# A change to a kernel

A Trainium2 kernel in raw Bass. Each change is traced through the code before it is run; then its result is given, and at the end why.

## The inputs

From the reference program:

~~~python
D_MODEL = 1024
BATCH = 1
SEQ = 1024
DEPTH = 2
N_A = DEPTH // 2
N_B = DEPTH - N_A
EPS = 1e-6
NH_A = 4
DV_A = D_MODEL // NH_A
DQK_A = DV_A // 2
CHUNK = 64
GATE_CAP = 15.0
QK_W = NH_A * DQK_A
V_W = NH_A * DV_A
IN_A = 2 * QK_W + 2 * V_W + 2 * NH_A
NH_B = 16
KVH_B = 2
GRP_B = NH_B // KVH_B
DH_B = 64
WINDOW = 128
BLK = WINDOW
D_FF = ((8 * D_MODEL // 3 + 255) // 256) * 256
kernel_name = "yoco_mlstm_swa_sink_hybrid"
_drawn_inputs = setup_inputs
def setup_inputs(seed: int = 0) -> dict:
    key = jax.random.key(seed)
    ks = jax.random.split(key, 24)
    f32 = jnp.float32
    nrm = lambda k, shape, scale: jax.random.normal(k, shape, f32) * scale
    b_i = nrm(ks[4], (N_A, NH_A), 0.1)
    b_f = 3.0 + nrm(ks[5], (N_A, NH_A), 0.5)
    return {
        "x": nrm(ks[0], (BATCH, SEQ, D_MODEL), 1.0),
        "a_norm": 1.0 + nrm(ks[1], (N_A, D_MODEL), 0.02),
        "a_w_in": nrm(ks[2], (N_A, D_MODEL, IN_A), D_MODEL ** -0.5),
        "a_b_gates": jnp.concatenate([b_i, b_f], axis=-1),
        "a_head_norm": 1.0 + nrm(ks[3], (N_A, V_W), 0.02),
        "a_w_out": nrm(ks[6], (N_A, V_W, D_MODEL), V_W ** -0.5),
        "kv_norm": 1.0 + nrm(ks[7], (D_MODEL,), 0.02),
        "w_kv": nrm(ks[8], (D_MODEL, 2 * KVH_B * DH_B), D_MODEL ** -0.5),
        "b_kv": nrm(ks[9], (2 * KVH_B * DH_B,), 0.02),
        "b_norm": 1.0 + nrm(ks[10], (N_B, D_MODEL), 0.02),
        "b_w_q": nrm(ks[11], (N_B, D_MODEL, NH_B * DH_B), D_MODEL ** -0.5),
        "b_b_q": nrm(ks[12], (N_B, NH_B * DH_B), 0.02),
        "b_sinks": nrm(ks[13], (N_B, NH_B), 0.5),
        "b_w_out": nrm(ks[14], (N_B, NH_B * DH_B, D_MODEL), (NH_B * DH_B) ** -0.5),
        "b_b_out": nrm(ks[15], (N_B, D_MODEL), 0.02),
        "ffn_norm": 1.0 + nrm(ks[16], (DEPTH, D_MODEL), 0.02),
        "w_gate_up": nrm(ks[17], (DEPTH, D_MODEL, 2 * D_FF), D_MODEL ** -0.5),
        "w_down": nrm(ks[18], (DEPTH, D_FF, D_MODEL), D_FF ** -0.5),
        "final_norm": 1.0 + nrm(ks[19], (D_MODEL,), 0.02),
    }
def setup_inputs(seed=0):
    import zlib
    import numpy as np
    out = dict(_drawn_inputs(seed))
    spreads = {}
    factors = {'a_head_norm': 5.13,
     'kv_norm': 8.0,
     'b_kv': 25.358,
     'b_norm': 8.0,
     'b_b_q': 8.0,
     'b_sinks': 64.0,
     'b_b_out': 26.237,
     'ffn_norm': 3.032,
     'final_norm': 8.04}
    for name, (base, spread) in spreads.items():
        noise = np.random.default_rng([zlib.crc32(name.encode()), seed]).standard_normal(out[name].shape)
        drawn = base * np.exp(spread * noise) if base else spread * noise
        out[name] = __import__('jax').numpy.asarray(drawn.astype(out[name].dtype))
    for name, factor in factors.items():
        out[name] = (out[name] * factor).astype(out[name].dtype)
    return out
~~~

## The kernel

This version passes the check below. Parts that the changes do not touch are left out, as marked.

~~~python
from contextlib import ExitStack
import concourse.bass as bass
from concourse import mybir
F32 = mybir.dt.float32
F32R = mybir.dt.float32r
U32 = mybir.dt.uint32
ALU = mybir.AluOpType
ACT = mybir.ActivationFunctionType
AX_X = mybir.AxisListType.X
P = 128
EPS = 1e-6
GATE_CAP = 15.0
NH_A = 4
NH_B = 16
DH_B = 64
RAW = 3
RING = 6
# ... lines 18 to 23 stand in the diff
BANK_4567 = {4: 1, 5: 1, 6: 1, 7: 1}
BANK_45 = {4: 1, 5: 1}
BANK_67 = {6: 1, 7: 1}
NORM = {0: 4, 1: 4, 2: 4, 3: 4}
# ... lines 28 to 30 left out
    for stage in stages:
# ... lines 32 to 34 left out
class BankUses:
    def __init__(self):
        self.before = [0] * 8
# ... lines 38 to 43 left out
    def stage(self, uses):
        base = {b: self.so_far(b) for b in uses}
        for b, n in uses.items():
            self.before[b] += n
        return base
# ... lines 49 to 55 left out
NQ = 7
# ... lines 57 to 64 left out
        self.index, self.layer, self.part, self.number, self.slot = index, layer, part, number, slot
# ... lines 66 to 75 left out
        self.rows = ()
class Unit:
    def __init__(self, base, turn=0):
        if isinstance(turn, int):
# ... lines 80 to 86 stand in the diff
        return Unit(self.base + k, self.turn)
def yoco_kernel(nc, x, a_norm, a_w_in, a_b_gates, a_head_norm, a_w_out, kv_norm, w_kv, b_kv,
                b_norm, b_w_q, b_b_q, b_sinks, b_w_out, b_b_out, ffn_norm, w_gate_up, w_down,
                final_norm, out):
    _, S, D = x.shape
    KT = D // P
    TT = S // P
# ... lines 94 to 96 left out
    DV = D // NH_A
    DQK = DV // 2
    assert S == 1024 and D == 1024 and DQK == P and FT % 2 == 0 and TT == 8 and KT == 8
    QK_SCALE = float(DQK) ** -0.5
# ... lines 101 to 112 stand in the diff
    items, rows, runs, run_rows = [], [], [[], []], [[], []]
    preps, load_at = [[], []], {}
    for l in range(2):
        def add_item(kind, width):
            it = Item(len(items), kind, l, width)
            items.append(it)
            runs[l].append(it)
            return it
        def add_row(part, number, slot):
            r = Resident(len(rows), l, part, number, slot)
# ... lines 123 to 192 left out
    def refill_needs(it, q):
        before = items[it.n - 1]
# ... lines 195 to 224 left out
    with ExitStack() as ctx:
        base = (nc.sbuf_base + 31) // 32 * 32
        KB = 1024
        TILE = 4 * KB
        o_xh, o_xl = base, base + 8 * TILE
        o_raw = o_xl + 8 * TILE
        o_ring = o_raw + RAW * TILE
        o_X = o_ring + 2 * RING * TILE
        o_R = o_X + 8 * TILE
        o_T = o_R + 8 * TILE
        o_C = o_T + 4 * TILE + 64
        def at(name, shape, off, dt=F32):
            return nc.alloc_sbuf_tensor_at(name, shape, dt, offset=off)
# ... lines 238 to 242 left out
        X = at("X", [P, TT, D], o_X)
        yT = at("yT", [P, KT, S], o_R)
# ... lines 245 to 297 left out
        qe = at("q_e_inter", [P, S], o_T + 2 * TILE)
        cols = at("gate_cols", [P, TT, 3, NH_A], o_T + 3 * TILE)
        decay = at("decay", [P, NH_A * TT], o_T + 3 * TILE + 512)
        hsq = at("h_sumsq", [P, 3, TT], o_T + 3 * TILE + 1024)
        dn = at("den", [P, TT, 3], o_T + 3 * TILE + 1280)
        hjunk = at("h_squares", [P, DV], o_T + 3 * TILE + 2048)
        G = at("gate_stack", [P, S], o_T)
        negm = at("neg_M", [NH_A, S], o_T + TILE)
        einter = at("e_inter", [NH_A, S], o_T + 2 * TILE)
        chunk_mask = at("chunk_mask", [NH_A, S], o)
# ... lines 308 to 317 stand in the diff
        key_lo = at("key_w_lo", [P, 1024], o_R + 7 * TILE, F32R)
        off = [o_C]
        def const(name, shape, dt=F32):
            n = 4
            for s in shape[1:]:
                n *= s
            t = at(name, shape, off[0], dt)
            off[0] += (n + 31) // 32 * 32
            assert off[0] <= nc.sbuf_usable_end
            return t
        ident = const("ident", [P, P])
        mask_neg = const("mask_neg", [P, P])
        keep_le = const("keep_le", [P, P])
        keepT_cur = const("keepT_cur", [P, P])
        keepT_prev = const("keepT_prev", [P, P])
        neghalf = const("neghalf", [P, TT])
        ssq = const("ssq", [P, TT])
        ms = const("ms", [P, TT])
        rstd = const("rstd", [P, TT])
        hn = const("head_norm", [P, KT])
        bgate = const("b_gates", [P, 2])
        mprev = const("m_prev", [NH_A, 3, TT])
        gcol = const("gain_cols", [P, 5, KT])
        bkv = const("b_kv", [P, 2])
# ... lines 342 to 348 stand in the diff
        raw_loaded = [sem(f"raw_loaded{r}") for r in range(RAW)]
        gate_w_cleared, gate_w_loaded = sem("gate_w_cleared"), sem("gate_w_loaded")
        unit_gained = sem("unit_gained")
        hi_ready, lo_ready = sem("hi_ready"), sem("lo_ready")
        unit_begun = sem("unit_begun")
        bank_full = [sem(f"bank_full{b}") for b in range(8)]
        bank_free = [sem(f"bank_free{b}") for b in range(8)]
# ... lines 356 to 363 left out
        ssum, hi_s, loA, loS = sem("stream_sums"), sem("stream_hi"), sem("stream_lo_plain"), sem("stream_lo_sums")
# ... lines 365 to 392 left out
        bout_loaded, bout_added = sem("bout_loaded"), sem("bout_added")
        scores_ready, probsT_ready, oT_ready = sem("scores_ready"), sem("probsT_ready"), sem("oT_ready")
        blank_set, sink_set, prev_copied, merged, negmax_ready = (
            sem("blank_set"), sem("sink_set"), sem("prev_copied"), sem("merged"), sem("negmax_ready"))
        probs_ready, rcp_ready, probs_scaled, pt_ready, oT_copied = (
            sem("probs_ready"), sem("rcp_ready"), sem("probs_scaled"), sem("pt_ready"), sem("oT_copied"))
# ... lines 399 to 411 left out
        def load_form(eng, r, q):
            if q == 0 and r.prep is None:
                done = 2 * r.number + (r.part == "down") + 1
                for b in range(3):
                    eng.wait_ge(head_stored[b], 16 * (3, 2, 2)[b] * done)
            if q == 0 and r.prep is not None:
                for b in range(2):
                    eng.wait_ge(prep_stored[b], staged(NQ * r.prep + NQ - 1, b))
            eng.dma_start(forms[:, r.slot, q].bitcast(F32), scr_w[r.layer, r.index % (4 + FP), q]).then_inc(row_in[q], 16)
# ... lines 421 to 470 left out
        def _(sp):
# ... lines 472 to 481 left out
            def load_head(h, turn, units=range(6)):
                first = [h * DQK, NH_A * DQK + h * DQK, 2 * NH_A * DQK + h * DV, 2 * NH_A * DQK + h * DV + P,
# ... lines 484 to 592 left out
            def store_prep(j, q):
                r, k = prep_rows[j], NQ * j + q
                sp.wait_ge(prep_lo, k + 1)
                sp.dma_start(scr_w[r.layer, r.index % (4 + FP), q], prep_out[k % 2][:].bitcast(F32)).then_inc(prep_stored[k % 2], 16)
# ... lines 597 to 610 left out
            def run(l):
# ... lines 612 to 614 left out
                for it in its:
# ... lines 616 to 619 left out
                    if i + 2 < len(its):
                        nxt = its[i + 2]
                        if i < 6 or i >= 8:
                            stream_used(it)
# ... lines 624 to 630 stand in the diff
                                    sp.wait_ge(y_stored[j], 32 * NH_A)
                            else:
                                sp.wait_ge(oT_stored, 32 * PAIRS)
                        if nxt.kind == "down":
# ... lines 635 to 695 left out
            sp.wait_ge(lo_ready, U_KV)
            sp.wait_ge(unit_begun, U_KV - 1)
# ... lines 698 to 706 left out
            for q in range(3, NQ):
                load_form(sp, out_rows[1], q)
# ... lines 709 to 711 left out
            for u in range(PAIRS):
                un = Unit(U_Q + u)
                raw_is_free(un)
                if u == 0:
                    sp.wait_ge(prod, NQ * last_of_run[0].n + un.raw + 1)
                dst = raw[:, un.raw, :].rearrange("p (k a d) -> p k a d", k=KT, a=2)
# ... lines 718 to 724 stand in the diff
            sp.wait_ge(oT_stored, 32 * 6)
            for i in range(2):
# ... lines 727 to 736 stand in the diff
        @block.gpsimd
        def _(pool):
            pool.memset(raw[:, 0, :], 0.0).then_inc(gate_w_cleared, 1)
            pool.memset(neghalf[:], -0.5).then_inc(const_step, 1)
            pool.memset(ident[:], 0.0).then_inc(const_step, 1)
            pool.memset(mask_neg[:], 0.0).then_inc(const_step, 1)
            for t in (keep_le, keepT_cur, keepT_prev):
# ... lines 744 to 761 left out
            def gain(u):
# ... lines 763 to 769 left out
                pool.tensor_tensor(v, v, g, ALU.mult).then_inc(unit_gained, 1)
# ... lines 771 to 791 left out
            def stream_sums(it, between=None):
# ... lines 793 to 796 left out
                if local(it) == 0:
                    pool.wait_ge(unit_begun, (U_KV, UNITS)[it.layer] - 1)
# ... lines 799 to 810 left out
            def stream_lo(it, q):
                m = mats[it.width]
                pool.wait_ge(hi_s, NQ * it.n + q + 1)
                pool.tensor_tensor(blocks(m[:, q, 1, :], it.width), stream_source(it, q),
                                   blocks(m[:, q, 0, :].bitcast(F32), it.width), ALU.subtract
                                   ).then_inc(loS, 4 if it.plain else 1)
# ... lines 817 to 895 left out
            pool.wait_ge(lo_ready, u3.n)
            pool.tensor_tensor(wl[:, u3.slot, :], raw[:, u3.raw, :], wh[:, u3.slot, :].bitcast(F32), ALU.subtract
                               ).then_inc(lo_ready, 1)
# ... lines 899 to 946 left out
            for q in SUM_A:
                stream_lo(items[0], q)
# ... lines 949 to 952 left out
            for j in range(1, 2 + PAIRS):
                gain(Unit(U_KV + j))
            pool.wait_ge(scores_ready, 1)
            pool.dma_start(bout[:], b_b_out[0, :].partition_broadcast(P)).then_inc(bout_loaded, 16)
# ... lines 957 to 963 stand in the diff
                stream_lo(runs[1][0], q)
            stream_sums(runs[1][1])
            run(1)
        @block.scalar
        def _(act):
            uses = BankUses()
            def write_hi(u):
# ... lines 971 to 977 stand in the diff
                if norm * TT + t:
                    act.wait_ge(ssq_ready, norm * TT + t)
                act.activation(junk[:], X[:, t, :], ACT.Square, accum_out=ssq[:, t:t + 1]).then_inc(ssq_ready, 1)
            def xt_hi(K, t):
                for j in range(2):
                    b = 2 * (t % 2) + j
                    act.wait_ge(bank_full[b], K[b] + t // 2 + 1)
                    act.activation(xh[:, 4 * j:4 * j + 4, t * P:(t + 1) * P],
                                   ps[:, b, :].rearrange("p (k n) -> p k n", k=4), ACT.Copy
# ... lines 987 to 1006 left out
            def stream_hi(it, q):
                if q in PLAIN_A or it.plain:
                    act.wait_ge(stream_loaded[stream_buffer(it)], stream_arrived[it.n])
                else:
                    act.wait_ge(ssum, 4 * it.n + (0, 1, 3, 3, 4)[SUM_A[q] + 1])
                if local(it):
                    act.wait_ge(prod, refill_needs(it, q))
                w = it.width
                act.activation(blocks(mats[w][:, q, 0, :], w), stream_source(it, q), ACT.Copy
                               ).then_inc(hi_s, 4 if it.plain and q == 3 else 1)
            def square_of(norm, i, t, e):
                act.wait_ge(ssq_ready, norm * TT + 2 * i + e)
                act.activation((junk_p if norm == 2 else junk_s)[:], X[:, t, :], ACT.Square,
                               accum_out=ssq[:, t:t + 1]).then_inc(ssq_ready, 1)
# ... lines 1021 to 1026 left out
            def x_form_hi(l, step, g):
# ... lines 1028 to 1033 left out
                if step == 6:
                    act.wait_ge(prod, NQ * runs[l][8].n + 4)
# ... lines 1036 to 1039 left out
                if g < 2 and step < 4:
                    act.wait_ge(prod, NQ * runs[l][7].n + q + 1)
                act.activation(quarter(g, q, 0), x_form_source(g, step), ACT.Copy).then_inc(done, 1)
# ... lines 1043 to 1048 left out
            def up_out(it, q):
# ... lines 1050 to 1056 left out
                if q == 0:
# ... lines 1058 to 1060 left out
                    act.activation(p11[:], ps[:, a, :], ACT.Copy).then_inc(u_act, 1)
                if q == 1:
# ... lines 1063 to 1065 left out
                    act.activation(p15[:], ps[:, c, :], ACT.Copy).then_inc(u_act, 1)
# ... lines 1067 to 1167 left out
            for half in range(2):
# ... lines 1169 to 1171 left out
                act.activation(ig[:, c], ps[0:NH_A, b, :], ACT.Tanh, scale=1.0 / GATE_CAP,
                               bias=bgate[0:NH_A, 1:2])
                act.activation(fg[:, c], ps[32:32 + NH_A, b, :], ACT.Tanh, scale=1.0 / GATE_CAP,
                               bias=bgate[32:32 + NH_A, 1:2]).then_inc(bank_free[b], 1)
# ... lines 1176 to 1190 left out
            def head(h, turn, first, last=False):
                un = [Unit(U_HEADS + j, turn) for j in range(6)]
# ... lines 1193 to 1206 left out
                for half in range(2):
                    act.wait_ge(bank_full[2 + half], K[2 + half] + 1)
# ... lines 1209 to 1213 left out
                def v_tiles(t0):
                    K = uses.stage(BANK_4567)
                    for t in range(t0, t0 + 4):
                        b = 4 + t % 4
                        act.wait_ge(bank_full[b], K[b] + 1)
                        act.activation(v1[:, t, 0:DV], ps[:, b, 0:DV], ACT.Copy).then_inc(bank_free[b], 1)
# ... lines 1220 to 1239 left out
                act.activation(flat, flat, ACT.Exp).then_inc(E_ready, 1)
# ... lines 1241 to 1245 left out
                def gate_sigmoid(j, half):
                    b_o = 2 * j + half
                    act.wait_ge(bank_full[b_o], Ko[j][b_o] + 1)
# ... lines 1249 to 1284 left out
            run(0)
            act.wait_ge(prod, NQ * (last_of_run[0].n + 1))
            for j in range(1, LEAD + 2):
# ... lines 1288 to 1336 stand in the diff
            uses = BankUses()
            def write_lo(u):
                if u.base >= UNITS:
                    return
                dve.wait_ge(hi_ready, u.n + 1)
                dve.tensor_tensor(unit_lo(u), unit_raw(u), unit_hi(u).bitcast(F32), ALU.subtract
                                  ).then_inc(lo_ready, 1)
            def mean_square(norm, t):
                dve.wait_ge(ssq_ready, norm * TT + t + 1)
                dve.tensor_scalar(ms[:, t:t + 1], ssq[:, t:t + 1], 1.0 / D, EPS, ALU.mult, ALU.add
# ... lines 1347 to 1376 left out
            def stream_lo(it, q):
                m = mats[it.width]
                if it.plain and q == 1:
                    dve.wait_ge(loS, 4 * it.n)
                dve.wait_ge(hi_s, NQ * it.n + (7 if it.plain and q == 3 else q + 1))
                dve.tensor_tensor(blocks(m[:, q, 1, :], it.width), stream_source(it, q),
                                  blocks(m[:, q, 0, :].bitcast(F32), it.width), ALU.subtract
                                  ).then_inc(loS if it.plain and q == 1 or not it.plain and q in SUM_A else loA,
                                             4 if it.plain and q == 1 else 1)
            def add_product(it, q):
# ... lines 1387 to 1390 left out
                if it.kind == "out" and it.rows[0].number == 0:
                    if l == 0:
                        dve.wait_ge(x_loaded[t], 32)
                    else:
                        dve.wait_ge(bout_added, TT)
# ... lines 1396 to 1401 left out
                before = x4_early[:, c] if it.n == 0 and q in (1, 6) else xv
                dve.tensor_tensor(xv, ps[:, s + BANK_OF[q], :], before, ALU.add).then_inc(d_add, 1)
# ... lines 1404 to 1619 left out
            def head(h, turn, first, last=False):
                un = [Unit(U_HEADS + j, turn) for j in range(6)]
# ... lines 1622 to 1624 left out
                Kq = uses.stage(BANK_01)
# ... lines 1626 to 1668 left out
                for j in range(2):
                    dve.wait_ge(bank_full[2 + j], K[2 + j] + 1)
# ... lines 1671 to 1674 left out
                for j in range(2):
                    dve.wait_ge(bank_full[j], Ks[j] + 1)
# ... lines 1677 to 1687 left out
                for c in range(TT):
# ... lines 1689 to 1694 left out
                    dve.wait_ge(bank_full[b], Ks[b] + i // 4 + 1)
# ... lines 1696 to 1701 left out
                    dve.reciprocal(dn[:, c, 2:3], dn[:, c, 1:2]).then_inc(den_ready, 1)
                    if c < TT - 1:
                        i = 2 * c + 1
                        b = 4 + i % 4
                        dve.wait_ge(bank_full[b], Ks[b] + i // 4 + 1)
# ... lines 1707 to 1709 left out
                        else:
                            dve.scalar_tensor_tensor(new, C[:, c % 2, 0:W1], decay[:, ds(h * TT + c, 1)],
                                                     ps[:, b, 0:W1], ALU.mult, ALU.add).then_inc(bank_free[b], 1)
# ... lines 1713 to 1717 left out
            dve.tensor_scalar(bq[:, 1, :], bq[:, 0, :], ATT_SCALE, None, ALU.mult).then_inc(bq_scaled, 1)
# ... lines 1719 to 1729 left out
            for half in range(2):
                dve.wait_ge(bank_full[half], K[half] + 1)
                dve.tensor_scalar(kTb[:, half * 512:half * 512 + 3 * P], ps[:, half, 0:3 * P], bkv[:, 0:1], None, ALU.add
                                  ).then_inc(bank_free[half], 1)
            dve.wait_ge(bank_full[2], K[2] + 1)
# ... lines 1735 to 1737 left out
            for j in range(3, LEAD + 2):
                write_lo(Unit(U_KV + j))
            K = uses.stage(BANK_45)
            for half in range(2):
                b = 4 + half
                dve.wait_ge(bank_full[b], K[b] + 1)
                dve.tensor_scalar(vT[:, half * 512:(half + 1) * 512], ps[:, b, :], bkv[:, 1:2], None, ALU.add
                                  ).then_inc(bank_free[b], 1)
            uses.stage(BANK_67)
            K = uses.stage(BANK_45)
            for j in range(2):
# ... lines 1749 to 1795 stand in the diff
            uses = BankUses()
            mm = nc.tensor.matmul
            after_pair = [False]
            def begin(first_matmul):
                first_matmul.then_inc(unit_begun, 2 if after_pair[0] else 1)
                after_pair[0] = False
            def three_passes(b, halves, ah, al, bh, bl, start, stop):
                c = [slice(half * 512, (half + 1) * 512) for half in range(2)]
                ms_ = [mm(ps[:, b + half, :], ah, t[:, c[half]], start=start and t is bh, stop=False)
                       for half in halves for t in (bh, bl)]
                ms_ += [mm(ps[:, b + half, :], al, bh[:, c[half]], start=False, stop=stop) for half in halves]
                if stop:
                    for half, m in zip(halves, ms_[-len(halves):]):
                        m.then_inc(bank_full[b + half], 1)
                return ms_[0]
            def columns(u, b0, K, between=None):
                pe.wait_ge(lo_ready, u.n + 1)
                for half in range(2):
                    pe.wait_ge(bank_free[b0 + half], K[b0 + half])
# ... lines 1815 to 1818 left out
            def column_step(u, b0, halves, k):
                w = slice(k * P, (k + 1) * P)
                m0 = three_passes(b0, halves, unit_hi(u)[:, w], unit_lo(u)[:, w],
                                  xh[:, k, :], xl[:, k, :], k == 0, k == KT - 1)
                if k == 0 and halves[0] == 0:
                    begin(m0)
            def x_transposes(norm, K, t):
                pe.wait_ge(xs_ready, norm * TT + t + 1)
                for j in range(2):
# ... lines 1828 to 1833 left out
                    m.then_inc(bank_full[b], 1)
            def end_of_norm(norm, Kn, u):
                K = uses.stage(BANK_45)
                for half in range(2):
                    if half == 0:
                        pe.wait_ge(lo_ready, u.n + 1)
# ... lines 1840 to 1848 left out
            def operands(it, q):
# ... lines 1850 to 1854 left out
                if it.opens_chunk:
                    pe.wait_ge(row_in[q], 16 * (it.rows[-1].index + 1))
# ... lines 1857 to 1859 left out
            def bank_is_read(it, q):
                before = items[it.n - 2] if local(it) >= 2 else None
                if OPENS[q] and before is not None:
                    if before.up:
                        pe.wait_ge(u_dve, 5 * up_no[before.n] + {0: 4, 1: 5 if before.plain else 3, 3: 1}[q])
                    else:
                        pe.wait_ge(d_add, NQ * down_no[before.n] + {0: 7, 1: 6, 3: 4}[q])
# ... lines 1867 to 1890 left out
            def plain_item(it):
# ... lines 1892 to 1895 left out
                def block_product(j, groups):
                    slot, block, bank = parts[j]
# ... lines 1898 to 1973 left out
            def head(h, turn, first):
                un = [Unit(U_HEADS + j, turn) for j in range(6)]
# ... lines 1976 to 2011 left out
                for c in range(TT):
                    t = slice(c * P, (c + 1) * P)
                    m = mm(ps[:, c // 4, (c % 4) * P:(c % 4 + 1) * P], kT[:, t], qT[:, t], start=True, stop=True)
                    if c % 4 == 3:
                        m.then_inc(bank_full[c // 4], 1)
                K = uses.stage(BANK_23)
                for c in range(TT):
                    b = 2 + c // 4
                    m = nc.tensor.transpose(ps[:, b, (c % 4) * P:(c % 4 + 1) * P], kT[:, c * P:(c + 1) * P], ident[:])
                    if c % 4 == 3:
                        m.then_inc(bank_full[b], 1)
# ... lines 2023 to 2026 left out
                def chunk(c):
# ... lines 2028 to 2042 left out
                    m.then_inc(bank_full[b], 1)
                    if c < TT - 1:
# ... lines 2045 to 2047 left out
                        mm(ps[:, b, 0:W1], kw[:, c, :], v1[:, c, :], start=True, stop=True
                           ).then_inc(bank_full[b], 1)
# ... lines 2050 to 2061 left out
            pe.wait_ge(lo_ready, key.n + 1)
            pe.wait_ge(d_add, NQ * down_no[last_of_run[0].n])
            pe.wait_ge(s_dve, 12)
            for k in range(KT):
# ... lines 2066 to 2072 left out
                for b in range(2):
                    m = mm(ps[:, b, 0:3 * P], al, xh[:, k, six[b]], start=False, stop=k == KT - 1)
                    if k == KT - 1:
                        m.then_inc(bank_full[b], 1)
# ... lines 2077 to 2086 left out
            m.then_inc(bank_full[2], 1)
# ... lines 2088 to 2092 left out
            def value_transposes(half):
                pe.wait_ge(bank_free[4 + half], K[4 + half])
                for c in range(4):
                    t = 4 * half + c
                    m = nc.tensor.transpose(ps[:, 4 + half, c * P:(c + 1) * P], vT[:, t * P:(t + 1) * P], ident[:])
                m.then_inc(bank_full[4 + half], 1)
            columns(Unit(U_Q), 6, K0, between=lambda i: value_transposes(i - 1) if i in (1, 2) else None)
            Kq = uses.stage({0: PAIRS - 1, 1: PAIRS - 1})
# ... lines 2101 to 2161 stand in the diff
def kernel(**inputs):
    import numpy as _np
    import concourse.bacc as _bacc
    from concourse import mybir as _mybir
# ... lines 2166 to 2177 left out
~~~

## The check

Each version is built for the chip and then run in the instruction-level simulator with its race detector on. The run must end, and the outputs must be finite and agree with the reference within bounds. A version can fail by a data race, a semaphore race, a deadlock, NaN or inf, wrong values, a read of memory that it has not written, or a refusal by the build. The simulator fills memory that was never written with NaN and refuses most reads of bytes that still belong to an earlier tile.

## Change 1, to the kernel above

~~~diff
--- before.py
+++ after.py
@@ -18,6 +18,9 @@
 LEAD = 4
 XS = 4
 NEG = -1e30
+FIRST_QUERY = 1 + 6 * NH_A + 2
+QUERY_SLOT = (2, 3, 4, 5, 0, 2, 3, 4)
+QUERY_AHEAD = 4
 BANK_01 = {0: 1, 1: 1}
 BANK_23 = {2: 1, 3: 1}
 BANK_012 = {0: 1, 1: 1, 2: 1}
@@ -80,7 +83,7 @@
             base, turn = base + RING * turn, 0
         self.base, self.turn = base, turn
         self.n = base + RING * turn
-        self.slot = (base + 5) % RING
+        self.slot = QUERY_SLOT[base - FIRST_QUERY] if base >= FIRST_QUERY else (base + 5) % RING
         self.raw = base % RAW
         self.in_loop = not isinstance(turn, int)
     def __add__(self, k):
@@ -101,12 +104,22 @@
     ATT_SCALE = float(DH_B) ** -0.5
     PAIRS = NH_B // 2
     HEAD_ROWS = 2 * NH_A - 1
-    STEPS = PAIRS * TT
+    BATCHES = PAIRS * TT // 2
+    OF_PAIR = TT // 2
+    QUERY_STEPS = [(u, half, k) for u in range(1, PAIRS) for half in range(2) for k in range(KT)]
+    def query_done(r):
+        return QUERY_AHEAD + (len(QUERY_STEPS) - QUERY_AHEAD) * min(r + 1, BATCHES - 3) // (BATCHES - 3)
+    def query_steps(r):
+        return QUERY_STEPS[0 if r < 0 else query_done(r - 1):query_done(r)]
+    for u in range(1, PAIRS):
+        for half in range(2):
+            assert query_done(OF_PAIR * u - 2 + 2 * half) >= QUERY_STEPS.index((u, half, KT - 1)) + 1
     U_GATES = 0
     U_HEADS = 1
     U_KV = U_HEADS + 6 * NH_A
     U_Q = U_KV + 2
     UNITS = U_Q + PAIRS
+    assert U_Q == FIRST_QUERY and len(QUERY_SLOT) == PAIRS
     dmas_of = [0 if u == U_GATES else 2 if u >= U_Q else 1 for u in range(UNITS)]
     arrived_at = [16 * sum(dmas_of[v] for v in range(u % RAW, u + 1, RAW)) for u in range(UNITS)]
     gain_of = [0 if u < U_KV else 1 if u < U_Q else 2 for u in range(UNITS)]
@@ -308,10 +321,10 @@
         diff = at("diff_row", [NH_A, S], o + TILE)
         kTb = at("kT_b", [P, S], o_T)
         vb = at("v_b", [P, TT, P], o_T + TILE)
-        PTc = at("probsT_cur", [P, 2, 2, P], o_T + 2 * TILE)
-        PTp = at("probsT_prev", [P, 2, 2, P], o_T + 2 * TILE + 2048)
-        Sm = at("S_merged", [P, 2, 2, P + 1], o_T + 3 * TILE)
-        Pr = at("probs", [P, 2, 2, P + 1], o_T + 3 * TILE + 2080)
+        PTc = at("probsT_cur", [P, 2, 4, P], o_T + 2 * TILE)
+        PTp = at("probsT_prev", [P, 2, 4, P], o_ring + 3 * TILE)
+        Sm = at("S_merged", [P, 2, 4, P + 1], o_T + 3 * TILE)
+        assert o_T + 3 * TILE + 2 * 4 * (P + 1) * 4 <= o_C
         vT = at("vT_b", [P, S], o_R + 7 * TILE)
         key_raw = at("key_w_raw", [P, 1024], o_T + TILE)
         key_hi = at("key_w_hi", [P, 1024], o_T + 3 * TILE, F32R)
@@ -342,7 +355,7 @@
         bq = const("b_q", [P, 2, PAIRS])
         sink = const("sinks", [P, NH_B])
         table_col = const("table_col", [P, 1])
-        st = const("softmax_cols", [P, 4, 3, 2])
+        st = const("softmax_cols", [P, 4, 3, 4])
         ps = ctx.enter_context(nc.psum_tensor("ps", [P, 8, 512], F32))
         def sem(name):
             return ctx.enter_context(nc.semaphore(name))
@@ -624,7 +637,7 @@
                         elif l == 0:
                             sp.wait_ge(y_gated, 4)
                         else:
-                            sp.wait_ge(oT_copied, STEPS)
+                            sp.wait_ge(oT_copied, BATCHES)
                         if nxt.kind == "out" and i == 2:
                             if l == 0:
                                 for j in range(2):
@@ -718,7 +731,7 @@
                 for a in range(2):
                     sp.dma_start(dst[:, :, a], wq[:, :, u, a]).then_inc(raw_loaded[un.raw], 16)
             def store_oT(u):
-                sp.wait_ge(oT_copied, TT * u + TT)
+                sp.wait_ge(oT_copied, OF_PAIR * u + OF_PAIR)
                 store_y(1, u, yT[:, u, :], oT_stored)
             for u in range(6):
                 store_oT(u)
@@ -727,10 +740,14 @@
                 load_stream(runs[1][i])
             sp.wait_ge(lo_ready, UNITS)
             sp.wait_ge(*x_free[1])
+            over_probs = (run_rows[1][0], NQ - 1)
             for q in range(NQ):
                 for r in run_rows[1][0:2]:
-                    load_form(sp, r, q)
+                    if (r, q) != over_probs:
+                        load_form(sp, r, q)
             store_oT(6)
+            sp.wait_ge(oT_ready, BATCHES)
+            load_form(sp, *over_probs)
             store_oT(7)
             run(1)
             sp.wait_ge(out_stored, 16 * TT)
@@ -957,7 +974,7 @@
             pool.wait_ge(bout_loaded, 16)
             pool.wait_ge(xs_ready, 3 * TT)
             for t in range(TT):
-                pool.wait_ge(scores_ready, 6 * t + 4)
+                pool.wait_ge(scores_ready, 3 * t + 2)
                 pool.tensor_tensor(X[:, t, :], X[:, t, :], bout[:], ALU.add).then_inc(bout_added, 1)
             stream_sums(runs[1][0])
             for q in SUM_A:
@@ -971,7 +988,9 @@
                 if u.base >= UNITS:
                     return
                 act.wait_ge(unit_gained, u.n + 1)
-                if u.in_loop or u.n >= RING:
+                if u.base > U_Q + LEAD:
+                    act.wait_ge(unit_begun, u.n - RING + 3)
+                elif u.in_loop or u.n >= RING:
                     act.wait_ge(unit_begun, u.n - RING + 2)
                 act.activation(unit_hi(u), unit_raw(u), ACT.Copy).then_inc(hi_ready, 1)
             def square(norm, t):
@@ -1288,49 +1307,52 @@
                 write_hi(Unit(U_KV + j))
             uses.stage(BANK_012)
             uses.stage(BANK_45)
-            def query_out(u, b0, K, k):
-                for half in range(2):
-                    act.wait_ge(bank_full[b0 + half], K[b0 + half] + k + 1)
-                    if half == 0 and u == PAIRS - 1:
-                        act.wait_ge(bout_added, TT)
-                    act.activation(yT[:, u, half * 512:(half + 1) * 512], ps[:, b0 + half, :], ACT.Identity,
-                                   bias=bq[:, 1, u:u + 1], scale=ATT_SCALE).then_inc(bank_free[b0 + half], 1)
+            def query_half(u, half, b, full):
+                act.wait_ge(bank_full[b], full)
+                if u == PAIRS - 1 and half == 0:
+                    act.wait_ge(bout_added, TT)
+                act.activation(yT[:, u, half * 512:(half + 1) * 512], ps[:, b, :], ACT.Identity,
+                               bias=bq[:, 1, u:u + 1], scale=ATT_SCALE).then_inc(bank_free[b], 1)
             write_hi(Unit(U_Q) + LEAD)
-            write_hi(Unit(U_Q + 1) + LEAD)
             act.wait_ge(bq_scaled, 1)
-            query_out(0, 6, uses.stage(BANK_67), 0)
+            K = uses.stage(BANK_67)
+            for half in range(2):
+                query_half(0, half, 6 + half, K[6 + half] + 1)
             uses.stage(BANK_45)
             Kq = uses.stage({0: PAIRS - 1, 1: PAIRS - 1})
-            for s in range(STEPS + 4):
-                u, n = divmod(s, TT)
-                if 0 <= s - (STEPS - 5) < NQ:
-                    stream_hi(runs[1][0], s - (STEPS - 5))
-                if s < STEPS:
-                    if n == 0 and 0 < u < PAIRS - 1:
-                        write_hi(Unit(U_Q + u + 1) + LEAD)
-                    if n == TT - 1 and u + 1 < PAIRS:
-                        query_out(u + 1, 0, Kq, u)
-                    if s >= 2:
-                        act.wait_ge(probs_ready, s - 1)
-                    if n < 2:
-                        act.activation(Sm[:, s % 2, :, P], sink[:, u::PAIRS], ACT.Copy).then_inc(sink_set, 1)
-                    if n > 0:
-                        act.wait_ge(scores_ready, s + 1)
-                        act.activation(Sm[:, s % 2, :, 0:P], ps[:, 2:4, 0:P], ACT.Copy).then_inc(prev_copied, 1)
-                e = s - 1
-                if 0 <= e < STEPS:
-                    act.wait_ge(negmax_ready, e + 1)
-                    if e >= 2:
-                        act.wait_ge(probsT_ready, e - 1)
-                    for a in range(2):
-                        m = act.activation(Pr[:, e % 2, a], Sm[:, e % 2, a], ACT.Exp, bias=st[:, e % 4, 0, a:a + 1],
-                                           accum_out=st[:, e % 4, 1, a:a + 1])
-                    m.then_inc(probs_ready, 1)
-                e = s - 4
-                if 0 <= e < STEPS:
+            for r in range(BATCHES + 3):
+                u, m = divmod(r, OF_PAIR)
+                if r < BATCHES:
+                    if r >= 2:
+                        act.wait_ge(probsT_ready, r - 1)
+                    act.activation(Sm[:, r % 2, :, P].rearrange("p (a i) -> p a i", a=2),
+                                   sink[:, u::PAIRS].unsqueeze(2).to_broadcast([P, 2, 2]), ACT.Copy).then_inc(sink_set, 1)
+                    act.wait_ge(scores_ready, r + 1)
+                    s0 = 2 + 2 * (r % 2)
+                    first = int(m == 0)
+                    act.activation(Sm[:, r % 2, first::1 + first, 0:P],
+                                   ps[:, s0:s0 + 2, :].rearrange("p a (i c) -> p (a i) c", i=2)[:, first::1 + first, 0:P],
+                                   ACT.Copy).then_inc(prev_copied, 1)
+                    if m == 0 and 0 < u < PAIRS - LEAD:
+                        write_hi(Unit(U_Q + u) + LEAD)
+                    for v, half, k in query_steps(r - 1) if r else ():
+                        if k == KT - 1:
+                            query_half(v, half, half, Kq[half] + v)
+                e = r - 3
+                if 0 <= e < BATCHES:
                     act.wait_ge(oT_ready, e + 1)
-                    act.activation(yT[:, e // TT, (e % TT) * P:(e % TT + 1) * P], ps[:, 6 + e % 2, 0:P], ACT.Copy
-                                   ).then_inc(oT_copied, 1)
+                    ue, me = divmod(e, OF_PAIR)
+                    act.activation(yT[:, ue, 2 * me * P:2 * (me + 1) * P], ps[:, 7, 0:2 * P],
+                                   ACT.Copy).then_inc(oT_copied, 1)
+                if r < BATCHES:
+                    act.wait_ge(negmax_ready, r + 1)
+                    for j in range(4):
+                        act_j = act.activation(Sm[:, r % 2, j], Sm[:, r % 2, j], ACT.Exp, bias=st[:, r % 4, 0, j:j + 1],
+                                               accum_out=st[:, r % 4, 1, j:j + 1])
+                    act_j.then_inc(probs_ready, 1)
+                for q in range(NQ):
+                    if r == BATCHES - 2 + q // 2:
+                        stream_hi(runs[1][0], q)
             run(1)
         @block.vector
         def _(dve):
@@ -1749,47 +1771,48 @@
                 dve.wait_ge(bank_full[4 + j], K[4 + j] + 1)
                 dve.tensor_copy(vb[:, 4 * j:4 * j + 4, :], ps[:, 4 + j, :].rearrange("p (c n) -> p c n", c=4)
                                 ).then_inc(bank_free[4 + j], 1)
-                write_lo(Unit(U_Q + j) + LEAD)
+                if j == 0:
+                    write_lo(Unit(U_Q) + LEAD)
             uses.stage({0: PAIRS - 1, 1: PAIRS - 1})
-            le = keep_le[:].bitcast(U32).unsqueeze(1).to_broadcast([P, 2, P])
-            cur = keepT_cur[:].unsqueeze(1).to_broadcast([P, 2, P])
-            prv = keepT_prev[:].unsqueeze(1).to_broadcast([P, 2, P])
-            for s in range(STEPS + 3):
-                u, n = divmod(s, TT)
-                if s in (STEPS - 3, STEPS, STEPS + 2):
-                    stream_lo(runs[1][0], {STEPS - 3: 0, STEPS: 3, STEPS + 2: 6}[s])
-                if s < STEPS:
-                    if n == 0 and 0 < u < PAIRS - 1:
-                        write_lo(Unit(U_Q + u + 1) + LEAD)
-                    if n == 0:
-                        if s >= 2:
-                            dve.wait_ge(probs_ready, s - 1)
-                        dve.memset(Sm[:, s % 2, :, 0:P], NEG).then_inc(blank_set, 1)
+            le = keep_le[:].bitcast(U32).unsqueeze(1).to_broadcast([P, 4, P])
+            cur = keepT_cur[:].unsqueeze(1).to_broadcast([P, 4, P])
+            prv = keepT_prev[:].unsqueeze(1).to_broadcast([P, 4, P])
+            for r in range(BATCHES + 2):
+                u, m = divmod(r, OF_PAIR)
+                if r < BATCHES:
+                    if m == 0:
+                        if r >= 2:
+                            dve.wait_ge(probsT_ready, r - 1)
+                        dve.memset(Sm[:, r % 2, 0::2, 0:P], NEG).then_inc(blank_set, 1)
                         dve.wait_ge(blank_set, u + 1)
-                    else:
-                        dve.wait_ge(prev_copied, (TT - 1) * u + n)
-                    if n < 2:
-                        dve.wait_ge(sink_set, 2 * u + n + 1)
-                    dve.wait_ge(scores_ready, s + 1)
-                    dve.copy_predicated(Sm[:, s % 2, :, 0:P], le, ps[:, 2:4, P:2 * P]).then_inc(merged, 1)
-                    dve.wait_ge(merged, s + 1)
-                    dve.tensor_reduce(st[:, s % 4, 0], Sm[:, s % 2], AX_X, ALU.max, negate=True).then_inc(negmax_ready, 1)
-                e = s - 2
-                if 0 <= e < STEPS:
-                    b = 4 + e % 2
+                    dve.wait_ge(prev_copied, r + 1)
+                    dve.wait_ge(sink_set, r + 1)
+                    dve.wait_ge(scores_ready, r + 1)
+                    s0 = 2 + 2 * (r % 2)
+                    dve.copy_predicated(Sm[:, r % 2, :, 0:P], le,
+                                        ps[:, s0:s0 + 2, :].rearrange("p a (i c) -> p (a i) c", i=2)[:, :, P:2 * P]
+                                        ).then_inc(merged, 1)
+                    dve.wait_ge(merged, r + 1)
+                    dve.tensor_reduce(st[:, r % 4, 0], Sm[:, r % 2], AX_X, ALU.max, negate=True).then_inc(negmax_ready, 1)
+                    if m == 0 and 0 < u < PAIRS - LEAD:
+                        write_lo(Unit(U_Q + u) + LEAD)
+                e = r - 1
+                if 0 <= e < BATCHES:
                     dve.wait_ge(probsT_ready, e + 1)
                     if e >= 2:
                         dve.wait_ge(oT_ready, e - 1)
-                    pT = ps[:, b, 0:2 * P].rearrange("p (a n) -> p a n", a=2)
+                    pT = ps[:, 6, :].rearrange("p (j n) -> p j n", j=4)
                     dve.tensor_tensor(PTc[:, e % 2], pT, cur, ALU.mult).then_inc(pt_ready, 1)
                     dve.tensor_tensor(PTp[:, e % 2], pT, prv, ALU.mult).then_inc(pt_ready, 1)
-                e = s - 1
-                if 0 <= e < STEPS:
-                    dve.wait_ge(probs_ready, e + 1)
-                    dve.reciprocal(st[:, e % 4, 2], st[:, e % 4, 1]).then_inc(rcp_ready, 1)
-                    dve.wait_ge(rcp_ready, e + 1)
-                    dve.tensor_tensor(Pr[:, e % 2, :, 0:P], Pr[:, e % 2, :, 0:P], st[:, e % 4, 2].unsqueeze(2).to_broadcast([P, 2, P]),
-                                      ALU.mult).then_inc(probs_scaled, 1)
+                if r < BATCHES:
+                    dve.wait_ge(probs_ready, r + 1)
+                    dve.reciprocal(st[:, r % 4, 2], st[:, r % 4, 1]).then_inc(rcp_ready, 1)
+                    dve.wait_ge(rcp_ready, r + 1)
+                    dve.tensor_tensor(Sm[:, r % 2, :, 0:P], Sm[:, r % 2, :, 0:P],
+                                      st[:, r % 4, 2].unsqueeze(2).to_broadcast([P, 4, P]), ALU.mult
+                                      ).then_inc(probs_scaled, 1)
+                if r >= BATCHES - 1:
+                    stream_lo(runs[1][0], 3 * (r - BATCHES + 1))
             run(1)
         @block.tensor
         def _(pe):
@@ -2101,61 +2124,64 @@
             assert uses.before[1] == x_free[1][1]
             for b in range(2, 6):
                 pe.wait_ge(bank_free[b], uses.before[b])
-            for s in range(STEPS + 3):
-                u, n = divmod(s, TT)
-                if s < STEPS:
-                    if s == 0:
-                        pe.wait_ge(lo_ready, U_Q + 2)
-                        for half in range(2):
-                            pe.wait_ge(bank_free[half], Kq[half])
-                        for k in range(2):
-                            column_step(Unit(U_Q + 1), 0, (0, 1), k)
-                        for half in range(2):
-                            pe.wait_ge(bank_free[6 + half], uses.before[6 + half])
-                    elif n == 0:
-                        pe.wait_ge(bank_free[1], Kq[1] + u)
-                    if s:
-                        pe.wait_ge(merged, s)
-                    c0 = 0 if n else P
-                    for a in range(2):
-                        r = slice(a * DH_B, (a + 1) * DH_B)
-                        m = mm(ps[:, 2 + a, c0:2 * P], yT[r, u, n * P:(n + 1) * P],
-                               kTb[r, (n - 1) * P + c0:(n + 1) * P], start=True, stop=True)
-                    m.then_inc(scores_ready, 1)
-                    if s and u + 1 < PAIRS and n < TT - 1:
-                        un = Unit(U_Q + u + 1)
-                        if n == 0:
-                            pe.wait_ge(lo_ready, un.n + 1)
-                            for half in range(2):
-                                pe.wait_ge(bank_free[half], Kq[half] + u)
-                        for k in ((0, 1) if n == 0 else (n + 1,)):
-                            column_step(un, 0, (0, 1), k)
-                e = s - 2
-                if 0 <= e < STEPS:
-                    b = 4 + e % 2
-                    pe.wait_ge(probs_scaled, e + 1)
-                    if e >= 2:
-                        pe.wait_ge(pt_ready, 2 * (e - 1))
-                    for a in range(2):
-                        m = nc.tensor.transpose(ps[:, b, a * P:(a + 1) * P], Pr[:, e % 2, a, 0:P], ident[:])
-                    m.then_inc(probsT_ready, 1)
-                e = s - 3
-                if 0 <= e < STEPS:
-                    ne, b = e % TT, 6 + e % 2
-                    if e >= 2:
-                        pe.wait_ge(oT_copied, e - 1)
-                    pe.wait_ge(pt_ready, 2 * (e + 1))
+            def out_values(e):
+                for i in range(2):
+                    ne = 2 * (e % OF_PAIR) + i
+                    c = slice(i * P, (i + 1) * P)
                     for a in range(2):
                         d = slice(a * DH_B, (a + 1) * DH_B)
-                        m = mm(ps[d, b, 0:P], vb[:, ne, d], PTc[:, e % 2, a], start=True, stop=ne == 0)
+                        p = mm(ps[d, 7, c], vb[:, ne, d], PTc[:, e % 2, 2 * a + i], start=True, stop=ne == 0,
+                               skip_group_check=True)
                     if ne:
                         for a in range(2):
                             d = slice(a * DH_B, (a + 1) * DH_B)
-                            m = mm(ps[d, b, 0:P], vb[:, ne - 1, d], PTp[:, e % 2, a], start=False, stop=True)
-                    m.then_inc(oT_ready, 1)
-            pe.wait_ge(oT_copied, STEPS)
-            pe.wait_ge(merged, STEPS)
-            pe.wait_ge(pt_ready, 2 * STEPS)
+                            p = mm(ps[d, 7, c], vb[:, ne - 1, d], PTp[:, e % 2, 2 * a + i], start=False, stop=True,
+                                   skip_group_check=True)
+                p.then_inc(oT_ready, 1)
+            def query_columns(r):
+                for v, half, k in query_steps(r):
+                    un = Unit(U_Q + v)
+                    if k == 0:
+                        pe.wait_ge(lo_ready, un.n + 1)
+                        pe.wait_ge(bank_free[half], Kq[half] + v - 1)
+                    column_step(un, 0, (half,), k)
+            for r in range(BATCHES + 2):
+                u, m = divmod(r, OF_PAIR)
+                if r < BATCHES:
+                    if r == 0:
+                        query_columns(-1)
+                        for half in range(2):
+                            pe.wait_ge(bank_free[6 + half], uses.before[6 + half])
+                    elif m in (0, 2) and u:
+                        pe.wait_ge(bank_free[m // 2], Kq[m // 2] + u)
+                    if r >= 2:
+                        pe.wait_ge(merged, r - 1)
+                    for i in range(2):
+                        n = 2 * m + i
+                        c0 = 0 if n else P
+                        for a in range(2):
+                            d = slice(a * DH_B, (a + 1) * DH_B)
+                            p = mm(ps[:, 2 + 2 * (r % 2) + a, i * 2 * P + c0:(i + 1) * 2 * P], yT[d, u, n * P:(n + 1) * P],
+                                   kTb[d, (n - 1) * P + c0:(n + 1) * P], start=True, stop=True)
+                    p.then_inc(scores_ready, 1)
+                    query_columns(r)
+                e = r - 1
+                if 0 <= e < BATCHES:
+                    pe.wait_ge(probs_scaled, e + 1)
+                    if e:
+                        pe.wait_ge(pt_ready, 2 * e)
+                    for j in range(4):
+                        p = nc.tensor.transpose(ps[:, 6, j * P:(j + 1) * P], Sm[:, e % 2, j, 0:P], ident[:])
+                    p.then_inc(probsT_ready, 1)
+                e = r - 2
+                if 0 <= e < BATCHES:
+                    if e:
+                        pe.wait_ge(oT_copied, e)
+                    pe.wait_ge(pt_ready, 2 * (e + 1))
+                    out_values(e)
+            pe.wait_ge(oT_copied, BATCHES)
+            pe.wait_ge(merged, BATCHES)
+            pe.wait_ge(pt_ready, 2 * BATCHES)
             run(1)
 _INS = ['x', 'a_norm', 'a_w_in', 'a_b_gates', 'a_head_norm', 'a_w_out', 'kv_norm', 'w_kv', 'b_kv', 'b_norm',
         'b_w_q', 'b_b_q', 'b_sinks', 'b_w_out', 'b_b_out', 'ffn_norm', 'w_gate_up', 'w_down', 'final_norm']
~~~

### Trace

**Step 1. Hunks.**
- Constants: `FIRST_QUERY`, `QUERY_SLOT`, `QUERY_AHEAD`. `Unit.slot` of the query units comes from the table.
- `STEPS` (64) becomes `BATCHES` (32) of two blocks each. `query_done` and `query_steps` spread the 112 query steps.
- `PTc`, `PTp` and `Sm` hold four matrices. `PTp` moves to `o_ring + 3 * TILE`, `Pr` goes, `st` widens.
- Sync: counts rescaled, and one form, `over_probs`, is loaded after `oT_ready` 32. Pool: `3 * t + 2`.
- Scalar: other `unit_begun` wait, batched sinks, previous-score copies, exp in place, oT copies from bank 7, `stream_hi` moved.
- Vector: batched merge, max, masks, scaling. `write_lo` and `stream_lo` moved.
- Tensor: scores in banks 2/3 or 4/5, transposes in bank 6, outputs in bank 7, queries one half at a time.

**Step 2. Unit indices.** `U_KV` = 25, `U_Q` = 27 = `FIRST_QUERY`, `UNITS` = 35. Could `QUERY_SLOT` be indexed past 7? The printed calls are `Unit(U_Q) + LEAD` (31) and `Unit(U_Q + u) + LEAD` for u = 1..3 (32..34). The old calls past 34 are gone.

**Step 3. Slot reuse.** Units 27..34 take slots 2,3,4,5,0,2,3,4. Unit 32 overwrites 27, so 28 must have begun, a count of 29, and 32-6+3 = 29. Unit 33 overwrites 28 and waits for 30, unit 34 overwrites 29 and waits for 31. Matmuls complete in program order, as the Trainium skill's TensorE page states, so a begun unit proves the previous one read. Unit 31 keeps slot 0 and the old wait. `column_step` with halves `(0,)` begins a unit once; halves `(1,)` do not.

**Step 4. Schedule of queries.** `query_done(-1)` = 4, and `query_done(r)` = 4 + 108·min(r+1,29)//29. Tightest assertions: u=6: done(22) = 89 ≥ 88 and done(24) = 97 ≥ 96; u=7: done(26) = 104 ≥ 104 and done(28) = 112 ≥ 112. u=1: done(2) = 15 ≥ 8, done(4) = 22 ≥ 16; u=4: 59 ≥ 56, 67 ≥ 64. All build assertions hold.

Scores of u, m=0 wait on `bank_free[0]` at `Kq + u`. Those columns were issued by round 4u-2, and scalar frees them by its iteration 4u-1, whose latest wait on tensor is for the scores of that round. Half 1 closes likewise at m=2. `bank_free[half], Kq + v - 1` before rewriting a bank is met by scalar iteration r at the latest, which needs `scores_ready` r+1, issued before `query_columns(r)`.

**Step 5. Late units.** Scalar writes unit 32 at r=4 (28 began at r=-1), 33 at r=8 (29 is step 16, done(3) = 18), 34 at r=12 (30 is step 32, done(7) = 33). Tensor first needs unit 32 at step 64, r=16. The gains of units 32..34 need lows of 29..31, which precede attention. No cycle.

**Step 6. Score banks.** Round r writes banks 2+2(r%2) and the next, after `merged` r-1, meaning batch r-2. Merge itself waits `prev_copied`, so both readers are finished and scalar and vector never read the bank together. At m=0 block 0 writes only columns P:2P, and the copy takes `1::2`, j = 1 and 3. The memset fills j = 0 and 2. The view `p (a i) c` has even step 256, so it is expressible.

**Step 7. `Sm` in place.** Could batch r overwrite `Sm[r%2]` while batch r-2 is being transposed? Scalar and vector wait `probsT_ready` r-1. Exp follows `negmax_ready`, which follows sink, copy and merge. Scaling waits `probs_ready` and `rcp_ready`; the transpose waits `probs_scaled`. The sink view `[P,2,2]` gives j = 2a+i head a*8+u, the old mapping. `st` rotates over four.

**Step 8. Banks 6 and 7.** Transposes of e wait `pt_ready` 2e, so batch e-1's two reads are over. `PTc[e%2]` and `PTp[e%2]` are rewritten after `oT_ready` e-1. Output e waits `oT_copied` e.

Does block i=1's `start=True` damage block i=0 in the same bank? It clears bits, not data, and block 0's accumulation is already issued and finished before it. Heads a=0 and a=1 write quadrants 0-1 and 2-3, so they do not clear each other. Indices `2 * a + i` agree throughout.

**Step 9. Round cycle.** Tensor iteration r: `oT_copied` r-2 comes from scalar iteration r, which needs scores r+1, `probsT_ready` r-1 and `oT_ready` r-2, all issued earlier. `pt_ready` 2(r-1) comes from vector iteration r-1, needing `probsT_ready` r-1. Last trips: tensor r=33 outputs batch 31, scalar r=34 copies it, vector r=32 masks it. All totals reach 32 and 64.

**Step 10. Space.** Sm takes 4128 bytes of the 4160 before `o_C`. PTc takes exactly 4096. Regions to `o_C`: 51 tiles = 208896, plus 64. Constants: 5·512 + 4·32 + 32+32+96+160+32 + 64+64+32+192 = 3392. The sum is 212352 over base, against about 212992 for 208 KiB. The growth is 96 bytes; the base's value is not printed, which leaves a small doubt.

**Step 11. `PTp` in the ring.** Which owners has tile 3 of the ring? The declarations of `wh`, `wl` and `forms` are left out. The table avoids slot 1, which fits hi and lo interleaved (tiles 2 and 3). Slot 1's last owner is then unit 26, read before the scores. `over_probs` (form 6 of its slot) fits a slot of forms starting at `o_raw`: 6 tiles on is `o_ring + 3 * TILE`. It waits `oT_ready` 32, after the final PTp read. That the first row of run 1 has the slot at `o_raw` is likewise unprinted.

**Step 12. Order of forms on `row_in[6]`.** Row 1's form now precedes row 0's. The printed wait is `16 * (it.rows[-1].index + 1)`. If the first item spans both rows, it needs both transfers. The number of rows per item is left out, but the two forms were already in flight together on this semaphore.

**Step 13. Streams and the pool.** `stream_sums` begins at `unit_begun` 34, when units 33 and 34 live in slots 3 and 4 rather than 2 and 3. Slot 4 was live at the same point in layer 0 (unit 23), slot 3 in old layer 1, so a shared buffer there would have clashed already. `stream_hi` starts at r=30, after the last query half at r=29. Vector's q = 0, 3, 6 at r = 31, 32, 33 follow scalar's r = 30, 31, 33. Streams load after six stores, needing `oT_copied` 24, reached at scalar r=26.

`bout_added` needs `scores_ready` 23 and scalar wants it at r=27, so it is met.

**Step 14. Weighing.** No printed line leads to a fault. The riskiest access is `PTp` over the ring, closed by the slot table at its start and `sp.wait_ge(oT_ready, BATCHES)` at its end, subject to the unprinted layout. The forecast is a pass.

Verdict before the run: it passes the check (chance of passing: 84 in 100).

### Result

The version passed the check.

## Why change 1 passed

A near version failed with a data race:

~~~text
RaceCondition: Single-core race (core 0)
WRITE(forms_59) without proper synchronization with prior op READ(probsT_prev_155) which is PE instruction #6227, but this WRITE is only synchronized with PE instructions through #6224. The current op is SDMA packets on HWDGE queue of SP (qSPDynamicHW) engines 0,1,2,3,4,5,6,7,8,9,10,11,12,13,14,15 (#425 on engine 0).
Prior Instruction I-19276 :  PE Matmult out=[dt.float32@ps_set+3584:[[4096, 64], [1, 128]]] in=[dt.float32@probsT_prev_155_set+512:[[1024, 128], [1, 128]], dt.float32@v_b_153_set+640:[[1024, 128], [1, 64]]] start_tensor_calc=False stop_tensor_calc=True tile_size=(128, 64) tile_position=(0, 0) 
[cut]
~~~

From that version to this one:

~~~diff
--- before.py
+++ after.py
@@ -2180,8 +2180,4 @@
                     pe.wait_ge(pt_ready, 2 * (e + 1))
                     out_values(e)
-            e = BATCHES - 1
-            pe.wait_ge(oT_copied, e)
-            pe.wait_ge(pt_ready, 2 * (e + 1))
-            out_values(e)
             pe.wait_ge(oT_copied, BATCHES)
             pe.wait_ge(merged, BATCHES)
~~~

The easiest place to break is the reuse of `probsT_prev`, now at `o_ring + 3 * TILE`, by the last form loaded. SP waits `sp.wait_ge(oT_ready, BATCHES)` and then calls `load_form(sp, *over_probs)`.

That protects the reads only if no reader follows the 32nd increment. Here tensor runs `range(BATCHES + 2)` with `e = r - 2`, so `out_values` runs once for each e = 0..31. Its `p.then_inc(oT_ready, 1)` sits on the final matmul of the batch, and matmuls complete in program order (the Trainium skill's TensorE page).

The near version called `out_values(31)` again after the loop. `oT_ready` was already 32 from the first call, so the form's write could overlap the second call's reads. The message fits exactly. PE is synchronized through #6224, and the repeat's third matmul, the first that reads `PTp`, is #6227. Its operands are bank 7 (3584), `probsT_prev` offset 512 (e % 2 = 1) and `v_b` offset 640 (block 5, so ne = 6, batch 31).

The deciding rule comes from code and message: the awaited count must include every reader. Dropping the repeat restores that.

The trace in hindsight. The forecast was right. Step 9 decided it, with tensor's last trip at r=33 and totals of 32 and 64, together with step 11, where the `oT_ready` 32 wait follows "the final PTp read". Step 11 rested on left-out declarations: the ring layout, the form's address and the first row's slot. The near version's message confirms that a form overlaps `probsT_prev`. Step 12 left open how many rows the first item spans, and step 10 left the SBUF base open. The pass settles that the build fits and that the simulator finds no race in the changed order of forms. It does not print the layout or the row count, and a chip run is not run.

To carry over. When a software-pipelined loop is rewritten and a buffer it reads is handed to a DMA on a semaphore count, count the trips and any tail call. Check that the awaited increment covers the very last read, since a repeated batch reads after the release.
